# A change to a kernel

A Trainium2 kernel in raw Bass. Each change is traced through the code before it is run; then its result is given, and at the end why.

## The inputs

From the reference program:

~~~python
D_MODEL = 1024
BATCH = 1
SEQ = 1024
DEPTH = 2
GDN_HEADS = 4
GDN_HEAD_DIM = 128
GDN_WIDTH = GDN_HEADS * GDN_HEAD_DIM
GDN_CHUNK = 64
SHORT_CONV = 4
SSD_HEADS = 8
SSD_HEAD_DIM = 64
SSD_WIDTH = SSD_HEADS * SSD_HEAD_DIM
SSD_GROUPS = 2
SSD_STATE = 128
SSD_CHUNK = 64
SSD_XBC = SSD_WIDTH + 2 * SSD_GROUPS * SSD_STATE
HY_SPLITS = (GDN_WIDTH, GDN_WIDTH, GDN_WIDTH, GDN_WIDTH, GDN_HEADS, GDN_HEADS, SSD_WIDTH, SSD_XBC, SSD_HEADS)
HY_IN = sum(HY_SPLITS)
HY_OUT = GDN_WIDTH + SSD_WIDTH
NSA_HEADS = 16
NSA_KV_GROUPS = 2
NSA_HEAD_DIM = 64
NSA_KV = NSA_KV_GROUPS * NSA_HEAD_DIM
CMP_BLOCK = 32
CMP_STRIDE = 16
CMP_HIDDEN = 256
SEL_BLOCK = 64
SEL_TOPK = 6
WINDOW = 512
Q_BLOCK = 64
NSA_SPLITS = (NSA_HEADS * NSA_HEAD_DIM,) + (NSA_KV,) * 6 + (3 * NSA_HEADS,)
NSA_IN = sum(NSA_SPLITS)
NSA_OUT = NSA_HEADS * NSA_HEAD_DIM
D_FF = 256 * ((8 * D_MODEL // 3 + 255) // 256)
FFN_CONV = 3
EPS = 1e-6
SEL_FORCE = 1e9
kernel_name = 'hybrid_gdn_ssd_nsa_convffn'
~~~

The reference program's inputs, by name, type and shape:

~~~text
x: float32 [1, 1024, 1024]
norm_mix: float32 [2, 1024]
norm_ffn: float32 [2, 1024]
norm_final: float32 [1024]
hy_w_in: float32 [1, 1024, 3600]
gdn_conv: float32 [1, 4, 1536]
gdn_a_log: float32 [1, 4]
gdn_dt_bias: float32 [1, 4]
gdn_norm: float32 [1, 128]
ssd_conv: float32 [1, 4, 1024]
ssd_conv_bias: float32 [1, 1024]
ssd_a_log: float32 [1, 8]
ssd_dt_bias: float32 [1, 8]
ssd_d: float32 [1, 8]
ssd_norm: float32 [1, 512]
hy_w_out: float32 [1, 1024, 1024]
nsa_w_in: float32 [1, 1024, 1840]
cmp_pos_k: float32 [1, 32, 64]
cmp_w1_k: float32 [1, 2048, 256]
cmp_w2_k: float32 [1, 256, 64]
cmp_pos_v: float32 [1, 32, 64]
cmp_w1_v: float32 [1, 2048, 256]
cmp_w2_v: float32 [1, 256, 64]
nsa_w_out: float32 [1, 1024, 1024]
ffn_w_up: float32 [2, 1024, 5632]
ffn_conv: float32 [2, 3, 5632]
ffn_conv_bias: float32 [2, 5632]
ffn_w_down: float32 [2, 2816, 1024]
~~~

## The kernel

This version passes the check below. Parts that the changes do not touch are left out, as marked.

~~~python
import concourse.bass as bass
from concourse import mybir
from contextlib import ExitStack
UPTO = 99
def hybrid_nsa_program(nc, x, norm_mix, norm_ffn, norm_final, hy_w_in, gdn_conv, gdn_a_log, gdn_dt_bias,
                       gdn_norm, ssd_conv, ssd_conv_bias, ssd_a_log, ssd_dt_bias, ssd_d, ssd_norm, hy_w_out,
                       nsa_w_in, cmp_pos_k, cmp_w1_k, cmp_w2_k, cmp_pos_v, cmp_w1_v, cmp_w2_v, nsa_w_out,
                       ffn_w_up, ffn_conv, ffn_conv_bias, ffn_w_down, out):
    f32, f32r, i32 = mybir.dt.float32, mybir.dt.float32r, mybir.dt.int32
    ALU, ACT, AX = mybir.AluOpType, mybir.ActivationFunctionType, mybir.AxisListType
    P = 128
    SEQ, DM = x.shape[1], x.shape[2]
    MT = DM // P
    TT = SEQ // P
    HALF = 512
    EPS = 1e-6
    GH, SH = 4, 8
    NH = GH + SH
    DFF = ffn_w_down.shape[1]
    FT = DFF // P
    GROUPS = [(0, 8), (8, 7), (15, 7)]
    H16, DH, JH, NG = 16, 64, 8, 2
    NC = (SEQ - 32) // 16 + 1
    NB = SEQ // 64
    BIG = 1e30
    C_MIX, C_FFN, C_FIN, C_GCONV, C_SCONV, C_SBIAS = 0, 2 * MT, 4 * MT, 5 * MT, 5 * MT + 48, 5 * MT + 80
    C_FCONV = 128
    C_FBIAS = C_FCONV + 6 * 2 * FT
    C_SNORM = C_FBIAS + 4 * FT
    C_GNORM = C_SNORM + 4
    C_POS = 512
    U_QKV, U_ZA, U_XBC, U_ZB, U_HOUT = 0, 12, 16, 24, 28
    U_FFN = [36, 126]
    U_NSA, U_NOUT = 104, 118
    ctx = ExitStack()
    with ctx:
        def sb(name, shape, dt=f32):
            return ctx.enter_context(nc.sbuf_tensor(name, shape, dt))
        def sem(name):
            return ctx.enter_context(nc.semaphore(name))
        with nc.sbuf_tensor("YH", [P, MT, SEQ], f32r) as YH, nc.sbuf_tensor("YL", [P, MT, SEQ], f32r) as YL:
            pass
        Z = sb("Z", [P, 2 * MT, SEQ])
        H = sb("H", [P, MT, SEQ])
        HT = H[:, :, :].rearrange("p m (a n) -> p (m a) n", a=2)
        WR = sb("WR", [P, 2, MT, P])
        WH = sb("WH", [P, 2, MT, P], f32r)
        WL = sb("WL", [P, 2, MT, P], f32r)
        with nc.sbuf_tensor("MH", [P, 8, SEQ], f32r) as MH, nc.sbuf_tensor("ML", [P, 8, SEQ], f32r) as ML:
            pass
        X = sb("X", [P, 19, SEQ])
        XF = X[:, :, :].rearrange("p m n -> p (m n)")
        PTF = sb("PTF", [P, C_POS + 32])
        IDENT, ONES = sb("IDENT", [P, P]), sb("ONES", [P, P])
        UT = sb("UT", [P, P])
        GWH, GWL = sb("GWH", [P, MT, 48], f32r), sb("GWL", [P, MT, 48], f32r)
        ALOG, DTB, DSK = sb("ALOG", [P, NH]), sb("DTB", [P, NH]), sb("DSK", [P, 4])
        EPSC = sb("EPSC", [P, 2])
        SM = sb("SM", [P, 12, 96])
        SMF = SM[:, :, :].rearrange("p k n -> p (k n)")
        GATE = SMF[:, 384:768].rearrange("p (c n) -> p c n", c=TT)
        BB = SMF[:, 0:2 * TT * NB].rearrange("p (i b) -> p i b", b=NB)
        W2K = SMF[:, 768:1024].rearrange("p (f n) -> p f n", f=2)
        W2V = SMF[:, 1024:1152].rearrange("p (f n) -> p f n", f=2)
        SLOPE = sb("SLOPE", [P, H16])
        STAT = sb("STAT", [P, 3, 8])
        QSC = sb("QSC", [P, MT])
        CST = sb("CST", [P, 2, 3, JH])
        ZF = Z[:, :, :].rearrange("p m n -> p (m n)")
        KS2, KW2 = (14, 15), (16, 17)
        W1 = [ZF[:, i * 4096:(i + 1) * 4096].rearrange("p (l n) -> p l n", l=16) for i in range(2)]
        KV2 = [Z[:, 8 + 2 * i:10 + 2 * i, :] for i in range(2)]
        BLK = [ZF[:, (12 + 2 * i) * SEQ:(12 + 2 * i) * SEQ + 16 * NG * NC].rearrange("p (l g n) -> p l g n", l=16, g=NG)
               for i in range(2)]
        H1 = X[:, 9, 0:4 * NG * NC].rearrange("p (f n) -> p f n", f=4)
        KCM = X[:, 18, 0:NG * NC].rearrange("p (g n) -> p g n", g=NG)
        VCM = X[0:NC, 18, 128:256].rearrange("p (g n) -> p g n", g=NG)
        NDC = ZF[:, 0:TT * NC].rearrange("p (c n) -> p c n", c=TT)
        TRI = ZF[:, 2320:2320 + NB * NB].rearrange("p (i j) -> p i j", i=NB)
        NDW, NDB = X[:, 18, 256:896], ZF[:, 2944:2944 + SEQ]
        IMPP = ZF[:, 640:640 + 16 * 65].rearrange("p (i n) -> p i n", i=16)
        VI, MUL, ADD = [ZF[:, 1680 + i * 128:1808 + i * 128].rearrange("p (c b) -> p c b", c=TT) for i in range(3)]
        IMP = ZF[:, 2064:2320].rearrange("p (i b) -> p i b", b=NB)
        SELB = [ZF[:, 640 + i * 9 * P:640 + (i + 1) * 9 * P] for i in range(2)]
        PTR = [ZF[:, (4 + 2 * i) * SEQ:(6 + 2 * i) * SEQ] for i in range(2)]
        RGT, REQ = [PTR[i][:, 1280:1280 + 512].rearrange("p (c i j) -> p c i j", c=2, i=NB) for i in range(2)]
        CPN = PTR[0][:, 1280:1280 + JH * NC].rearrange("p (h n) -> p h n", h=JH)
        SR = [X[:, 8, :], X[:, 9, :], X[:, 10, :], X[:, 12, :]]
        OACC = Z[:, 8:16, :]
        VS, VW = 11, 13
        slopes = [2.0 ** (-8.0 * (h + 1) / H16) for h in range(H16)]
        OPENING = JH // 2
        cmp_order = [(2, g * JH, qt) for g in range(NG) for qt in reversed(range(TT))]
        long_windows = [(1, g * JH + 2 * m, qt) for g in range(NG) for qt in (7, 6, 5, 4) for m in range(4)]
        short_windows = [(1, g * JH + 2 * m, qt) for g in range(NG) for m in range(4) for qt in (3, 0, 2, 1)]
        steps = long_windows[:OPENING] + cmp_order[:1]
        at_ = OPENING
        for i in range(NG * TT):
            n_ = 1 if 2 <= i < 2 + OPENING else 2
            steps += cmp_order[i + 1:i + 2] + long_windows[at_:at_ + n_]
            at_ += n_
        first_select = [len(steps) // 2 + 4, len(steps) + 2]
        steps += short_windows
        SELECTED = len(steps)
        couples = [(g, c, TT - 1 - c) for g in range(NG) for c in range(TT // 2)]
        steps += [(0, g * JH + 2 * m, qt) for g, qa, qb in couples for m in range(JH // 2) for qt in (qb, qa)]
        PER_COUPLE = JH
        cmp_no = [sum(1 for st in steps[:p] if st[0] == 2) for p in range(len(steps) + 1)]
        def keys_of(qt, b):
            return (0, qt + 1) if b == 0 else (max(qt - 4, 0), min(qt, 4) + 1)
        pair_groups = [0]
        for b_, h_, qt_ in steps:
            pair_groups.append(pair_groups[-1] + (2 if b_ == 2 else (2 * keys_of(qt_, b_)[1] + 3) // 4))
        def selected_bias(p):
            b, h, qt = steps[p]
            at = 0 if qt < TT // 2 else TT - 1 - qt + 1
            return SELB[((p - SELECTED) // PER_COUPLE) % 2][:, at * P:(at + qt + 1) * P]
        def scores_of(p):
            return SR[(2 * p) % 4][:, 0:JH * NC].rearrange("p (h n) -> p h n", h=JH)
        MHF, MLF = [t[:, :, :].rearrange("p m n -> p (m n)") for t in (MH, ML)]
        LV = X[:, 18, 0:7 * P].rearrange("p (l n) -> p l n", l=7)
        LT = X[:, 18, 7 * P:8 * P]
        GWR = SMF[:, 0:MT * 48].rearrange("p (k n) -> p k n", k=MT)
        XI = SMF[:, 9 * 96:9 * 96 + 2 * P].rearrange("p (a n) -> p a n", a=2).bitcast(i32)
        PS = ctx.enter_context(nc.psum_tensor("PS", [P, 8, HALF], f32))
        PSF = PS[:, :, :].rearrange("p b n -> p (b n)")
        def ps_pair(a):
            return PSF[:, (4 + 2 * a) * HALF:(6 + 2 * a) * HALF]
        def X2(ap, k):
            return ap[:, k * SEQ:(k + 1) * SEQ]
        def out_tile(k):
            return 8 + k
        def gemm_ps(slot):
            return PSF[:, slot * 1024:slot * 1024 + 1024]
        xt_scratch = nc.dram_tensor("xt_scratch", [P, MT * SEQ], f32).ap()
# ... lines 136 to 168 left out
        def small(k, heads=NH):
            return SM[:, k, 0:TT * heads].rearrange("p (c h) -> p c h", c=TT)
        BETA, GAM, EGT, EL, EGL, DTT, GG = (small(k) for k in range(7))
        T0_, T1_, T2_, T3_ = (small(k) for k in range(7, 11))
        BEG = small(11, GH)
        GP = X[:, 17, 0:TT * 16].rearrange("p (c n) -> p c n", c=TT)
        def chunk(c):
            return slice(c * P, (c + 1) * P)
        def heads4(ap):
            return ap.rearrange("p (h n) -> p h n", h=4)
        def heads8(ap):
            return ap.rearrange("p (h n) -> p h n", h=8)
        def head(ap, h):
            return ap[:, h * P:(h + 1) * P]
        A_, DT_, EG_, BM_, M_, MT_, KBG_ = [], [], [], [], [], [], []
        QKT_, KD_, VB_, QD_ = [], [], [], []
# ... lines 185 to 196 left out
        U_, S_ = X[:, 16, 0:512], X[:, 16, 512:1024]
        def lv(pair, l, p):
            return 12 * pair + 2 * (l - 1) + p + 1
        def lm(pair, l, p):
            return 10 * pair + 2 * (l - 1) + p + 1
        def lb(pair, l, p):
            return 14 * pair + 2 * l + p + 1
        HF = H[:, :, :].rearrange("p m n -> p (m n)")
        W8_, EG8_ = [HF[:, 0:1024], HF[:, 1024:2048]], [HF[:, 2048:3072], HF[:, 3072:4096]]
        XD_ = [HT[:, 8], HT[:, 9]]
        XE_ = [HT[:, 10], HT[:, 11]]
        BT_ = [HT[:, 12], HT[:, 13]]
        HS_, HD_ = HT[:, 14], HT[:, 15]
# ... lines 210 to 234 left out
        def _(sp):
# ... lines 236 to 240 left out
            def load(n, slot, src):
                if not isinstance(n, int) or n >= 2:
                    sp.wait_ge(w_split, n - 1)
                sp.dma_start(WR[:, slot, 0:src.shape[1], :], src).then_inc(w_loaded[slot], 16)
            def columns(n0, w, col0, count):
                for u in range(count):
                    load(n0 + u, u % 2, w[:, :, col0 + u * P:col0 + (u + 1) * P])
# ... lines 248 to 278 left out
            if UPTO >= 4:
# ... lines 280 to 297 left out
                for d in range(2):
                    sp.dma_start(W2K[:, :, d * 64:d * 64 + 64], cmp_w2_k[0].rearrange("(f p) n -> p f n", p=P)).then_inc(w2_loaded, 16)
                sp.dma_start(W2V, cmp_w2_v[0].rearrange("(f p) n -> p f n", p=P)).then_inc(w2_loaded, 16)
                columns(U_NOUT, nsa_w_out[0].rearrange("(k p) n -> p k n", p=P), 0, MT)
            if UPTO >= 5:
# ... lines 303 to 313 left out
        def _(pool):
            n_chain = [0]
            def link(ins):
                n_chain[0] += 1
                ins.then_inc(pool_chain, 1)
                pool.wait_ge(pool_chain, n_chain[0])
# ... lines 320 to 327 left out
            def split(n, slot, k, loads):
                pool.wait_ge(w_loaded[slot], loads)
                if not isinstance(n, int) or n >= 2:
                    pool.wait_ge(gemm_done, n - 1)
                pool.tensor_tensor(WH[:, slot, 0:k, :], WR[:, slot, 0:k, :], ONES[:, :].unsqueeze(1).broadcast_to([P, k, P]),
                                   ALU.mult).then_inc(w_hi, 1)
                pool.wait_ge(w_hi, n + 1)
                pool.tensor_tensor(WL[:, slot, 0:k, :], WR[:, slot, 0:k, :], WH[:, slot, 0:k, :].bitcast(f32),
                                   ALU.subtract).then_inc(w_split, 1)
            def splits(n0, count, k=MT):
                for n in range(n0, n0 + count):
                    split(n, n % 2, k, 16 * (n // 2 + 1))
            def loop_splits(n0, pairs, k):
                with pool.Fori(0, pairs) as j:
                    for s in range(2):
                        split(j * 2 + (n0 + s), s, k, j * 16 + 16 * (n0 // 2 + 1))
            def gate_split(loads, count):
                pool.wait_ge(gw_loaded, loads)
                link(pool.tensor_copy(GWH[:, :, 0:count], GWR[:, :, 0:count]))
                pool.tensor_tensor(GWL[:, :, 0:count], GWR[:, :, 0:count], GWH[:, :, 0:count].bitcast(f32),
                                   ALU.subtract).then_inc(gw_split, 1)
            def y_lower(r, y0):
                for m in range(MT):
                    pool.wait_ge(yh_ready, r * MT + m + 1)
                    pool.tensor_tensor(YL[:, m, :], X[:, 17 + m % 2, :], YH[:, m, :].bitcast(f32),
                                       ALU.subtract).then_inc(y_ready, 1)
# ... lines 354 to 359 left out
            def prep(c):
                p = c % 2
                pool.wait_ge(dec_ready, 2 * c + 1)
                pool.tensor_tensor(heads4(A_[p]), heads4(A_[p]), LT.unsqueeze(1).broadcast_to([P, GH, P]),
                                   ALU.mult).then_inc(dmask, 1)
                pool.wait_ge(dec_ready, 2 * c + 2)
                pool.tensor_tensor(heads4(DT_[p]), heads4(DT_[p]), UT[:, :].unsqueeze(1).broadcast_to([P, GH, P]),
                                   ALU.mult).then_inc(tmask, 1)
                pool.wait_ge(eg_ready, c + 1)
                if c >= 2:
                    pool.wait_ge(o_ready, c - 1)
                pool.tensor_tensor(heads4(QD_[p]), qv[:, :, chunk(c)], heads4(EG_[p]), ALU.mult).then_inc(qd_ready, 1)
# ... lines 372 to 417 left out
            def ffn_splits(l, norm_no, y0):
                n0 = U_FFN[l]
                splits(n0, 2)
                y_lower(norm_no, y0)
                for first, count in GROUPS:
                    skip = 1 if first == 0 else 0
                    loop_splits(n0 + 2 * skip, count - skip, MT)
                    loop_splits(n0 + 2 * count, MT // 2, count)
                    n0 += 2 * count + MT
# ... lines 427 to 436 left out
            for m in range(MT):
                for part in range(2):
                    pool.wait_ge(slopes_ready, 2 * m + part + 1)
                    pool.memset(QSC[64 * part:64 * part + 64, m:m + 1], DH ** -0.5 / slopes[2 * m + part]).then_inc(slopes_ready, 1)
            pool.wait_ge(slopes_ready, 1 + H16)
            pool.wait_ge(slopes_ready, 1 + H16)
# ... lines 443 to 457 left out
            pool.iota(VI[0:64], pattern=[[-2, TT], [1, NB]], base=0, channel_multiplier=0,
                      allow_small_or_imprecise_dtypes=True).then_inc(ndc_ready, 1)
            pool.wait_ge(ndc_ready, 1)
            pool.iota(VI[64:P], pattern=[[-2, TT], [1, NB]], base=-1, channel_multiplier=0,
                      allow_small_or_imprecise_dtypes=True).then_inc(ndc_ready, 1)
            pool.wait_ge(ndc_ready, 2)
            link(pool.memset(TRI, 1.0))
            pool.affine_select(out=TRI, in_=TRI, compare_op=ALU.is_gt, fill=0.0, base=0,
                               pattern=[[1, NB], [-1, NB]], channel_multiplier=0).then_inc(ndc_ready, 1)
            link(pool.memset(IMPP, 0.0))
            link(pool.iota(NDB, pattern=[[1, SEQ]], base=-(SEQ - P), channel_multiplier=-1, allow_small_or_imprecise_dtypes=True))
            link(pool.affine_select(out=NDB, in_=NDB, compare_op=ALU.is_ge, fill=-BIG, base=SEQ - P,
                                    pattern=[[-1, SEQ]], channel_multiplier=1))
            for p, (b, h, qt) in enumerate(steps):
                if b == 2:
                    pool.wait_ge(c_sub, cmp_no[p] + 1)
                    pool.tensor_tensor(scores_of(p), scores_of(p), SLOPE[:, h:h + JH].unsqueeze(2).broadcast_to([P, JH, NC]),
                                       ALU.mult).then_inc(c_mul, 1)
            pool.wait_ge(bb_ready, NG * TT // 2)
            for c, (g, qa, qb) in enumerate(couples):
                if c >= 2:
# ... lines 479 to 492 left out
        def _(act):
            n_chain = [0]
            def link(ins):
                n_chain[0] += 1
                ins.then_inc(act_chain, 1)
                act.wait_ge(act_chain, n_chain[0])
            def norm(r, n0=None):
                for m in range(MT):
                    if n0 is None:
                        act.wait_ge(xt_used if m % 2 == 0 else xt_used_odd, m // 2 + 1)
                    else:
                        act.wait_ge(psum_free, n0 + m + 1)
                    if m >= 2:
                        act.wait_ge(sq_used, r * MT + m - 1)
                    act.activation(X[:, 16 + m % 2, :], H[:, m, :], ACT.Square).then_inc(sq_ready, 1)
                act.wait_ge(ss_ready, r + 1)
                act.activation(X[:, 16, :], PSF[:, 4 * HALF:6 * HALF], ACT.Sqrt, scale=1.0 / DM, bias=EPSC[:, 0:1]).then_inc(rt_ready, 1)
            def norm_upper(r):
                for m in range(MT):
                    act.wait_ge(yf_ready, r * MT + m + 1)
                    act.activation(YH[:, m, :], X[:, 17 + m % 2, :], ACT.Copy).then_inc(yh_ready, 1)
# ... lines 514 to 525 left out
            def conv_tap(n, tile, wcol, bcol):
                act.wait_ge(gemm_done, n + 1)
                bias = 0.0 if bcol is None else PTF[:, bcol:bcol + 1]
                act.activation(X[:, tile, :], gemm_ps(n % 2), ACT.Identity, scale=PTF[:, wcol:wcol + 1], bias=bias).then_inc(tap_ready, 1)
                act.wait_ge(psum_free, n + 1)
                act.activation(X[:, tile, :], X[:, tile, :], ACT.Silu).then_inc(conv_act, 1)
            for n in range(12):
# ... lines 533 to 540 left out
                if 3 <= n <= 10:
# ... lines 542 to 545 left out
                    s = float(128.0) if t < 4 else 1.0
                    act.activation(X2(HF, 4 + t % 2), ps_pair(t % 2), ACT.Sqrt, scale=s, bias=EPSC[:, 1:2] if t < 4 else EPSC[:, 0:1]).then_inc(cn_rt, 1)
            act.wait_ge(sm_v, 1)
            link(act.activation(T0_, T0_, ACT.Abs))
# ... lines 550 to 559 left out
            def prep(c):
                p = c % 2
                act.wait_ge(dif_ready, 2 * c + 1)
                act.activation(A_[p], A_[p], ACT.Exp, scale=-1.0).then_inc(dec_ready, 1)
                act.wait_ge(dif_ready, 2 * c + 2)
                act.activation(DT_[p], DT_[p], ACT.Exp).then_inc(dec_ready, 1)
                if c >= 2:
                    act.wait_ge(u_ready, c - 1)
                act.activation(EG_[p], PS[:, 4 + 3 * p, :], ACT.Exp).then_inc(eg_ready, 1)
# ... lines 569 to 663 left out
            for u in range(14):
                n = U_NSA + u
                act.wait_ge(gemm_done, n + 1)
                act.activation(X[:, u, 0:HALF], gemm_ps(n % 2)[:, 0:HALF], ACT.Copy, scale=QSC[:, u:u + 1] if u < MT else 1.0).then_inc(n_half, 1)
            act.wait_ge(gp_ready, 2)
            act.activation(GATE, PS[:, 4, 0:TT * 48].rearrange("p (c n) -> p c n", c=TT), ACT.Exp, scale=-1.0).then_inc(gate_e, 1)
            for i, t in enumerate((VS, VW)):
                act.wait_ge(v_t, i + 1)
                act.activation(X[:, t, :], gemm_ps(i), ACT.Copy).then_inc(v_sb, 1)
            for i in range(4):
                act.wait_ge(h1_ready, i + 1)
                act.wait_ge(k2_loaded, 16 * 16)
                act.activation(H1[:, i, :], PS[:, i, 0:NG * NC], ACT.Silu).then_inc(h1_sb, 1)
            def exp_step(p):
                b, h, qt = steps[p]
                if b == 2:
                    act.wait_ge(c_mul, cmp_no[p] + 1)
                    act.activation(scores_of(p), scores_of(p), ACT.Exp).then_inc(p_ready, 2)
                    return
                w = keys_of(qt, b)[1] * P
                for n in (2 * p, 2 * p + 1):
                    act.wait_ge(neg_ready, n + 1)
                    act.activation(SR[n % 4][:, 0:w], SR[n % 4][:, 0:w], ACT.Exp, scale=-1.0, bias=STAT[:, 0, n % 8:n % 8 + 1],
                                   accum_out=STAT[:, 1, n % 8:n % 8 + 1]).then_inc(p_ready, 1)
            def evacuate(p):
                b, h, qt = steps[p]
                tiles, rows = (JH, NC) if b == 2 else (2 * keys_of(qt, b)[1], P)
                if p >= 2:
                    act.wait_ge(pv_done, p - 1)
                for i, g in enumerate(range(pair_groups[p], pair_groups[p + 1])):
                    w = min(4, tiles - 4 * i) * P
                    act.wait_ge(tr_done, g + 1)
                    act.activation(PTR[p % 2][0:rows, i * 512:i * 512 + w], PS[0:rows, 4 + g % 2, 0:w], ACT.Copy).then_inc(pt_sb, 1)
# ... lines 697 to 714 left out
        def _(dve):
            n_chain = [0]
            def link(ins):
                n_chain[0] += 1
                ins.then_inc(dve_chain, 1)
                dve.wait_ge(dve_chain, n_chain[0])
            def norm_sums(r, m):
                if m == 0:
                    return
                dve.wait_ge(sq_ready, r * MT + m + 1)
                if m == 1:
                    dve.tensor_tensor(X[:, 18, :], X[:, 16, :], X[:, 17, :], ALU.add).then_inc(sq_used, 2)
                else:
                    ins = dve.tensor_tensor(X[:, 18, :], X[:, 18, :], X[:, 16 + m % 2, :], ALU.add)
                    ins.then_inc(sq_used, 1)
                dve.wait_ge(sq_used, r * MT + m + 1)
            def norm_apply(r, wcol, y0):
                dve.wait_ge(rt_ready, r + 1)
                link(dve.reciprocal(X[:, 16, :], X[:, 16, :]))
                for m in range(MT):
                    if m >= 2:
                        dve.wait_ge(y_ready, y0 + m - 1)
                    dve.scalar_tensor_tensor(out=X[:, 17 + m % 2, :], in0=H[:, m, :], scalar=PTF[:, wcol + m:wcol + m + 1],
                                             in1=X[:, 16, :], op0=ALU.mult, op1=ALU.mult).then_inc(yf_ready, 1)
# ... lines 739 to 751 left out
            def conv_taps(n, tile, wcol, stride):
                for d in range(1, 4):
                    if d == 1:
                        dve.wait_ge(tap_ready, conv_no[0] + 1)
                        conv_no[0] += 1
                    ins = dve.scalar_tensor_tensor(out=X[:, tile, d:], in0=gemm_ps(n % 2)[:, 0:SEQ - d],
                                                   scalar=PTF[:, wcol + (3 - d) * stride:wcol + (3 - d) * stride + 1],
                                                   in1=X[:, tile, d:], op0=ALU.mult, op1=ALU.add)
                    if d < 3:
                        link(ins)
                    else:
                        ins.then_inc(psum_free, 1)
# ... lines 764 to 788 left out
            dve.wait_ge(sm_a, 3)
            dve.tensor_scalar(T1_, T0_, 1.0, None, ALU.add).then_inc(sm_v, 1)
            link(dve.tensor_scalar(BETA[:, :, 0:GH], BETA[:, :, 0:GH], 1.0, None, ALU.add))
            link(dve.reciprocal(BETA[:, :, 0:GH], BETA[:, :, 0:GH]))
# ... lines 793 to 808 left out
            def early(c):
# ... lines 810 to 814 left out
                if c >= 2:
                    dve.wait_ge(bm_ready, lb(c // 2 - 1, 6, p))
                dve.tensor_scalar(A_[p], DT_[p], 0.0, None, ALU.max).then_inc(dif_ready, 1)
                dve.wait_ge(dif_ready, 2 * c + 1)
                dve.tensor_scalar(DT_[p], DT_[p], 0.0, None, ALU.min).then_inc(dif_ready, 1)
                dve.wait_ge(kt_ready, c + 1)
                dve.tensor_tensor(heads4(KBG_[p]), heads4(PS[:, 5, :]), BEG[:, c, :].unsqueeze(2).broadcast_to([P, GH, P]),
# ... lines 822 to 881 left out
            def prep_state(c):
# ... lines 883 to 888 left out
                dve.wait_ge(sbc_dif, c + 1)
                dve.tensor_scalar(W8, W8, 0.0, None, ALU.min).then_inc(sdt_raw, 1)
                dve.wait_ge(xtok_ready, c + 1)
                if c >= 2:
# ... lines 893 to 895 left out
            def weights_state(c):
                dve.wait_ge(cb_ready, c + 1)
                dve.wait_ge(sdt_mask, c + 1)
                for g in range(2):
                    w = heads4(W8_[c % 2][:, g * 512:(g + 1) * 512])
                    dve.tensor_tensor(w, w, PS[:, 2, g * P:(g + 1) * P].unsqueeze(1).broadcast_to([P, 4, P]),
                                      ALU.mult).then_inc(w_ready, 1)
# ... lines 903 to 929 left out
            def residual(n0, r, last):
                for m in range(MT):
                    n = n0 + m
                    dve.wait_ge(gemm_done, n + 1)
                    dve.tensor_tensor(H[:, m, :], H[:, m, :], gemm_ps(n % 2), ALU.add).then_inc(psum_free, 1)
                    if last and m >= 1:
                        norm_sums(r, m - 1)
                if last:
                    norm_sums(r, MT - 1)
            dve.wait_ge(restored, 16)
            residual(U_HOUT, 1, UPTO > 2)
            def ffn(l, norm_no, y0, last):
# ... lines 942 to 945 left out
                for first, count in GROUPS:
                    with dve.Fori(0, count) as j:
                        for s in range(2):
                            dve.wait_ge(f_tap, j * 2 + (2 * pairs + s + 1))
                            for d in (1, 2):
                                tap = C_FCONV + l * 6 * FT + (2 - d) * 2 * FT + s * FT + first
                                dve.scalar_tensor_tensor(out=X[:, 16 + s, d:], in0=gemm_ps(s)[:, 0:SEQ - d],
                                                         scalar=PTF[:, bass.ds(j + tap, 1)], in1=X[:, 16 + s, d:],
                                                         op0=ALU.mult, op1=ALU.add).then_inc(f_tap2 if d == 1 else psum_free, 1)
                                if d == 1:
                                    dve.wait_ge(f_tap2, j * 2 + (2 * pairs + s + 1))
# ... lines 957 to 979 left out
            for u in range(14):
                n = U_NSA + u
                dve.wait_ge(gemm_done, n + 1)
                dve.wait_ge(n_half, u + 1)
                dve.tensor_scalar(X[:, u, HALF:], gemm_ps(n % 2)[:, HALF:], QSC[:, u:u + 1] if u < MT else 1.0, None,
                                  ALU.mult).then_inc(psum_free, 1)
            dve.wait_ge(gate_e, 1)
            link(dve.tensor_scalar(GATE, GATE, 1.0, None, ALU.add))
            dve.reciprocal(GATE, GATE).then_inc(gate_ready, 1)
            dve.wait_ge(k2_loaded, 16 * 16)
            for i in range(2):
                for g in range(NG):
                    src = bass.AP(KV2[i].tensor, KV2[i].offset + g * SEQ, [list(KV2[i].ap[0]), [2, 16], [16, NC]])
                    dve.tensor_tensor(BLK[i][:, :, g, :], src, PTF[:, C_POS + 16 * i:C_POS + 16 * i + 16].unsqueeze(2).broadcast_to([P, 16, NC]),
                                      ALU.add).then_inc(blk_ready, 1)
            dve.wait_ge(kv_ready, 1)
            dve.tensor_copy(KCM, PS[:, 4, 0:NG * NC].rearrange("p (g n) -> p g n", g=NG)).then_inc(kv_sb, 1)
            dve.tensor_copy(VCM, PS[0:NC, 5, 0:P].rearrange("p (g n) -> p g n", g=NG)).then_inc(kv_sb, 1)
            dve.wait_ge(ndc_ready, 3)
            link(dve.tensor_scalar(MUL, VI, -1.0, None, ALU.is_lt))
            link(dve.tensor_scalar(ADD, VI, -1.0, 1e9, ALU.is_ge, ALU.mult))
            link(dve.tensor_scalar(VI, VI, 0.0, -2e9, ALU.is_gt, ALU.mult))
            link(dve.tensor_tensor(ADD, ADD, VI, ALU.add))
            link(dve.memset(MUL[:, :, 0:1], 0.0))
            link(dve.memset(ADD[:, :, 0:1], 1e9))
            def cmp_front(p):
                b, h, qt = steps[p]
                cs, top = scores_of(p), CST[:, cmp_no[p] % 2, 0, :]
                dve.wait_ge(sc_ready, 2 * p + 2)
                if p >= 2:
                    dve.wait_ge(tr_done, pair_groups[p - 1])
                    dve.wait_ge(imp_c, cmp_no[p - 1])
                dve.tensor_tensor(cs.rearrange("p (e h) n -> p e h n", e=2), PS[:, 0:4:2, 0:4 * NC].rearrange("p e (h n) -> p e h n", h=4),
                                  NDC[:, qt, :].unsqueeze(1).unsqueeze(1).broadcast_to([P, 2, 4, NC]), ALU.add).then_inc(neg_ready, 2)
                dve.wait_ge(neg_ready, 2 * p + 2)
                link(dve.tensor_reduce(out=top, in_=cs, op=ALU.max, axis=AX.X))
                link(dve.tensor_scalar(top, top, -1e20, None, ALU.max))
                dve.tensor_tensor(cs, cs, top.unsqueeze(2).broadcast_to([P, JH, NC]), ALU.subtract).then_inc(c_sub, 1)
            def cmp_back(p):
                b, h, qt = steps[p]
                cs, rs, scale = scores_of(p), CST[:, cmp_no[p] % 2, 1, :], CST[:, cmp_no[p] % 2, 2, :]
                dve.wait_ge(p_ready, 2 * p + 2)
                link(dve.tensor_reduce(out=rs, in_=cs, op=ALU.add, axis=AX.X))
                link(dve.tensor_scalar(rs, rs, 1e-30, None, ALU.max))
                link(dve.reciprocal(rs, rs))
                link(dve.tensor_tensor(scale.rearrange("p (m e) -> p e m", e=2), rs.rearrange("p (e m) -> p e m", e=2),
                                       GATE[:, qt, h:h + JH].rearrange("p (m e) -> p e m", e=2), ALU.mult))
                link(dve.tensor_tensor(CPN, cs, rs.unsqueeze(2).broadcast_to([P, JH, NC]), ALU.mult))
                dve.tensor_reduce(out=IMPP[:, (h // JH) * TT + qt, 1:1 + NC], in_=CPN.rearrange("p h n -> p n h"), op=ALU.add,
                                  axis=AX.X).then_inc(imp_c, 1)
# ... lines 1030 to 1043 left out
            def cols(g, t):
                return IMPP[:, g * TT:(g + 1) * TT, t:t + 4 * NB - 3:4]
            def importance(g):
                v = IMP[:, g * TT:(g + 1) * TT, :]
                dve.wait_ge(imp_c, (g + 1) * TT)
                link(dve.tensor_tensor(v, cols(g, 1), cols(g, 2), ALU.add))
                link(dve.tensor_tensor(v, v, cols(g, 3), ALU.add))
                link(dve.scalar_tensor_tensor(out=v, in0=v, scalar=2.0, in1=cols(g, 0), op0=ALU.mult, op1=ALU.add))
                link(dve.tensor_tensor(v, v, cols(g, 4), ALU.add))
                link(dve.tensor_tensor(v, v, MUL, ALU.mult))
                link(dve.tensor_tensor(v, v, ADD, ALU.add))
            def select(k, done):
                dve.wait_ge(imp_c, done)
                v = IMP[:, 2 * k:2 * k + 2, :]
                vi, vj = v.unsqueeze(3).broadcast_to([P, 2, NB, NB]), v.unsqueeze(2).broadcast_to([P, 2, NB, NB])
                link(dve.tensor_tensor(RGT, vj, vi, ALU.is_gt))
                link(dve.tensor_tensor(REQ, vj, vi, ALU.is_equal))
                link(dve.tensor_tensor(REQ, REQ, TRI.unsqueeze(1).broadcast_to([P, 2, NB, NB]), ALU.mult))
                link(dve.tensor_tensor(RGT, RGT, REQ, ALU.add))
                link(dve.tensor_reduce(out=v, in_=RGT, op=ALU.add, axis=AX.X))
                dve.tensor_scalar(BB[:, 2 * k:2 * k + 2, :], v, 5.5, -BIG, ALU.is_ge, ALU.mult).then_inc(bb_ready, 1)
            def bias_step(p):
                b, h, qt = steps[p]
                if b == 2:
                    cmp_front(p)
                    return
                w = keys_of(qt, b)[1] * P
                if b == 0:
                    dve.wait_ge(selb_ready, 2 * ((p - SELECTED) // PER_COUPLE) + 2)
                    bias = selected_bias(p)
                else:
                    dve.wait_ge(wb_ready, 1)
                    bias = NDW[:, 640 - w:640]
                for n in (2 * p, 2 * p + 1):
                    dve.wait_ge(sc_ready, n + 1)
                    if p >= 2:
                        dve.wait_ge(tr_done, pair_groups[p - 1])
                        dve.wait_ge(imp_c, cmp_no[p - 1])
                    dve.tensor_tensor_reduce(out=SR[n % 4][:, 0:w], in0=gemm_ps(n % 2)[:, 0:w], in1=bias, scale=-slopes[h + n % 2],
                                             scalar=3e38, op0=ALU.add, op1=ALU.min,
                                             accum_out=STAT[:, 0, n % 8:n % 8 + 1]).then_inc(neg_ready, 1)
            def out_step(p):
                b, h, qt = steps[p]
                if b == 2:
                    cmp_out(p)
                    return
                at = (2 * p) % 8
                dve.wait_ge(p_ready, 2 * p + 2)
                scale = STAT[:, 2, at:at + 2]
                link(dve.reciprocal(scale, STAT[:, 1, at:at + 2]))
                link(dve.tensor_tensor(scale, scale, GATE[:, qt, (1 + b) * H16 + h:(1 + b) * H16 + h + 2], ALU.mult))
                dve.wait_ge(pv_done, p + 1)
                if p >= 1:
                    dve.wait_ge(o_used, 2 * p)
                for i in range(2):
                    o = OACC[:, h // 2, qt * P + i * DH:qt * P + i * DH + DH]
                    if p < OPENING:
                        dve.tensor_scalar(o, PS[:, 6 + p % 2, i * DH:i * DH + DH], STAT[:, 2, at + i:at + i + 1], None,
                                          ALU.mult).then_inc(o_used, 1)
                        continue
                    dve.scalar_tensor_tensor(out=o, in0=PS[:, 6 + p % 2, i * DH:i * DH + DH], scalar=STAT[:, 2, at + i:at + i + 1], in1=o,
                                             op0=ALU.mult, op1=ALU.add).then_inc(o_used, 1)
            bias_step(0)
            for p in range(len(steps)):
                if p + 1 < len(steps):
                    bias_step(p + 1)
                if steps[p][0] == 2:
                    cmp_back(p)
                if p >= 1:
                    out_step(p - 1)
                for g in range(NG):
                    k, between = divmod(p - first_select[g], 4)
                    if k == 0 and between == 0:
                        importance(g)
                    if 0 <= k < TT // 2 and between == 1:
                        select(g * TT // 2 + k, cmp_no[p + 1])
            out_step(len(steps) - 1)
            for m in range(MT):
                dve.wait_ge(ot_hi, m + 1)
# ... lines 1123 to 1135 left out
        def _(pe):
            def unit(n, slot, k, hi, lo, first_of=None):
                pe.wait_ge(w_split, n + 1)
                if not isinstance(n, int) or n >= 2:
                    pe.wait_ge(psum_free, n - 1)
                for i in range(k):
                    if first_of is not None:
                        pe.wait_ge(y_ready, first_of + i + 1)
                    for w, y in ((WH, hi), (WH, lo), (WL, hi)):
                        for a in range(2):
                            ins = pe.matmul(PS[:, 2 * slot + a, :], w[:, slot, i, :], y[:, i, a * HALF:(a + 1) * HALF],
                                            start=(i == 0 and w is WH and y is hi), stop=(i == k - 1 and w is WL))
                ins.then_inc(gemm_done, 1)
            def units(n0, count, first_of=None):
                for u in range(count):
                    unit(n0 + u, u % 2, MT, YH, YL, first_of if u == 0 else None)
            def norm_sum(r):
                pe.wait_ge(sq_used, (r + 1) * MT)
                for a in range(2):
                    ins = pe.matmul(PS[:, 4 + a, :], ONES[:, :], X[:, 18, a * HALF:(a + 1) * HALF], start=True, stop=True)
                ins.then_inc(ss_ready, 1)
            pe.wait_ge(consts, 3)
            pe.wait_ge(par_loaded, 16 * len(par_pieces))
            for s, rows in enumerate((P, P, P, C_GNORM + 1 - 3 * P, 32)):
                ins = pe.transpose(PSF[:, 4 * HALF + s * P:4 * HALF + s * P + rows], X[0:rows, s, 0:P], IDENT[0:rows, 0:rows])
            ins.then_inc(par_t, 1)
            pe.wait_ge(x_loaded, 16 * TT)
            for m in range(MT):
                if m >= 2:
                    pe.wait_ge(xt_used if m % 2 == 0 else xt_used_odd, m // 2)
                for tt in range(TT):
                    ins = pe.transpose(gemm_ps(m % 2)[:, chunk(tt)], Z[:, tt, chunk(m)], IDENT[:, :])
# ... lines 1168 to 1184 left out
            def gate_columns(count, done):
                for tt in range(TT):
                    for i in range(MT):
                        for w, y in ((GWH, YH), (GWH, YL), (GWL, YH)):
                            ins = pe.matmul(PS[:, 4, tt * count:(tt + 1) * count], y[:, i, chunk(tt)], w[:, i, 0:count],
                                            start=(i == 0 and w is GWH and y is YH), stop=(i == MT - 1 and w is GWL))
                ins.then_inc(done, 1)
# ... lines 1192 to 1198 left out
            def each(out, lhs, rhs, done):
                for h in range(GH):
                    ins = pe.matmul(head(out, h), head(lhs, h), head(rhs, h), start=True, stop=True)
                ins.then_inc(done, 1)
# ... lines 1203 to 1380 left out
            gate_columns(48, gp_ready)
            for i, t in enumerate((VS, VW)):
                pe.wait_ge(psum_free, U_NSA + 14)
                for tt in range(TT):
# ... lines 1385 to 1388 left out
            for i in range(2):
                pe.wait_ge(blk_ready, 2 * i + 2)
                for f in range(2):
                    for l in range(16):
                        ins = pe.matmul(PS[:, 2 * i + f, 0:NG * NC], W1[i][:, l, f * P:(f + 1) * P],
                                        BLK[i][:, l].rearrange("p g n -> p (g n)"), start=(l == 0), stop=(l == 15))
                    ins.then_inc(h1_ready, 1)
            pe.wait_ge(h1_sb, 4)
            pe.wait_ge(w2_loaded, 48)
            pe.wait_ge(gate_e, 1)
            for f in range(2):
                pe.matmul(PS[:, 4, 0:NG * NC], W2K[:, f, :], H1[:, f, :], start=(f == 0), stop=(f == 1))
            for g in range(NG):
                for f in range(2):
                    ins = pe.matmul(PS[0:NC, 5, g * DH:(g + 1) * DH], H1[:, 2 + f, g * NC:(g + 1) * NC], W2V[:, f, :],
                                    start=(f == 0), stop=(f == 1))
            ins.then_inc(kv_ready, 1)
            def head_part(h):
                return slice(64 * (h % 2), 64 * (h % 2) + 64)
            def scores(p):
                b, h, qt = steps[p]
                if p >= 1:
                    pe.wait_ge(neg_ready, 2 * p)
                if b == 2:
                    for j in range(JH):
                        part = head_part(j)
                        ins = pe.matmul(PS[:, 2 * (j % 2), (j // 2) * NC:(j // 2 + 1) * NC], X[part, (h + j) // 2, chunk(qt)],
                                        KCM[part, h // JH, :], start=True, stop=True)
                    ins.then_inc(sc_ready, 2)
                    return
                first, tiles = keys_of(qt, b)
                kt = (KS2, KW2)[b][h // JH]
                for a in range(0, tiles * P, HALF):
                    e = min(tiles * P, a + HALF)
                    for i in range(2):
                        part = head_part(h + i)
                        ins = pe.matmul(gemm_ps(i)[:, a:e], X[part, h // 2, chunk(qt)], X[part, kt, first * P + a:first * P + e],
                                        start=True, stop=True)
                        if e == tiles * P:
                            ins.then_inc(sc_ready, 1)
            def turn(p):
                b, h, qt = steps[p]
                tiles = JH // 2 if b == 2 else keys_of(qt, b)[1]
                rows = NC if b == 2 else P
                for i, g in enumerate(range(pair_groups[p], pair_groups[p + 1])):
                    if g >= 2:
                        pe.wait_ge(pt_sb, g - 1)
                    for k in range(4 * i, min(4 * i + 4, 2 * tiles)):
                        j, t = divmod(k, tiles)
                        if t == 0:
                            pe.wait_ge(p_ready, 2 * p + j + 1)
                        src = scores_of(p)[:, (k % 2) * 4 + k // 2, :] if b == 2 else SR[(2 * p + j) % 4][:, t * P:(t + 1) * P]
                        ins = pe.transpose(PS[0:rows, 4 + g % 2, (k - 4 * i) * P:(k - 4 * i + 1) * P], src, IDENT[:, :])
                    ins.then_inc(tr_done, 1)
                    if p >= 1:
                        values(p - 1, i, pair_groups[p + 1] - pair_groups[p])
            def values(p, part, parts):
                b, h, qt = steps[p]
                g = h // JH
                if part == 0:
                    pe.wait_ge(pt_sb, pair_groups[p + 1])
                    if p >= 2:
                        pe.wait_ge(o_used, 2 * (p - 1))
                n = JH if b == 2 else 2 * keys_of(qt, b)[1]
                mine = range(n * part // parts, n * (part + 1) // parts)
                if b == 2:
                    for j in mine:
                        ins = pe.matmul(PS[:, 6 + p % 2, j * DH:(j + 1) * DH], PTR[p % 2][0:NC, j * P:(j + 1) * P], VCM[:, g, :],
                                        start=True, stop=True)
                else:
                    first, tiles = keys_of(qt, b)
                    for k in mine:
                        i, t = divmod(k, tiles)
                        ins = pe.matmul(PS[:, 6 + p % 2, i * DH:i * DH + DH], PTR[p % 2][:, k * P:(k + 1) * P],
                                        X[:, (VS, VW)[b], (first + t) * P + g * DH:(first + t) * P + g * DH + DH],
                                        start=(t == 0), stop=(t == tiles - 1))
                if part == parts - 1:
                    ins.then_inc(pv_done, 1)
            pe.wait_ge(kv_sb, 2)
            scores(0)
            for p in range(len(steps)):
                if p + 1 < len(steps):
                    scores(p + 1)
                turn(p)
            values(len(steps) - 1, 0, 1)
            pe.wait_ge(o_used, 2 * len(steps))
            for m in range(MT):
                if m >= 2:
# ... lines 1477 to 1496 left out
_INS = ["x", "norm_mix", "norm_ffn", "norm_final", "hy_w_in", "gdn_conv", "gdn_a_log", "gdn_dt_bias", "gdn_norm",
# ... lines 1498 to 1500 left out
_OUTS = [((1, 1024, 1024), "float32")]
def kernel(**inputs):
# ... lines 1503 to 1508 left out
    for name in _INS:
        a = _np.ascontiguousarray(inputs[name])
        arrays[f"in_{name}_dram"] = a
        args.append(nc.dram_tensor(f"in_{name}_dram", a.shape, _mybir.dt.from_np(a.dtype), kind="ExternalInput").ap())
    for i, (shape, dtype) in enumerate(_OUTS):
        dt = _mybir.dt.from_np(_np.dtype(dtype))
        args.append(nc.dram_tensor(f"out_{i}_dram", shape, dt, kind="ExternalOutput").ap())
# ... lines 1516 to 1519 left out
~~~

## The check

Each version is built for the chip and then run in the instruction-level simulator with its race detector on. The run must end, and the outputs must be finite and agree with the reference within bounds. A version can fail by a data race, a semaphore race, a deadlock, NaN or inf, wrong values, a read of memory that it has not written, or a refusal by the build. The simulator fills memory that was never written with NaN and refuses most reads of bytes that still belong to an earlier tile. The race detector takes semaphore waits and drains, with what follows from them, as order. Queue order serves between TensorE's matmuls and transposes, except in the row-tile case below; on another engine it does not order a compute instruction's write after an earlier compute instruction's read, whatever the distance. It also counts as data races, when nothing orders them, two engines on one PSUM bank and 32-partition quadrant, reads included; two matmuls from different row tiles of one tiling mode into one bank and quadrant; and two Pool instructions in which different Q7 cores both read or both write the same 16 partitions, the cores being counted from each operand's start partition. A wait on an engine's compute instruction covers its earlier compute instructions. Most reads of SBUF or PSUM bytes last written under another tensor's name are refused, padding included.

## Change 1, to the kernel above

~~~diff
--- before.py
+++ after.py
@@ -72,7 +72,7 @@
         KV2 = [Z[:, 8 + 2 * i:10 + 2 * i, :] for i in range(2)]
         BLK = [ZF[:, (12 + 2 * i) * SEQ:(12 + 2 * i) * SEQ + 16 * NG * NC].rearrange("p (l g n) -> p l g n", l=16, g=NG)
                for i in range(2)]
-        H1 = X[:, 9, 0:4 * NG * NC].rearrange("p (f n) -> p f n", f=4)
+        H1 = X[:, 12, 0:4 * NG * NC].rearrange("p (f n) -> p f n", f=4)
         KCM = X[:, 18, 0:NG * NC].rearrange("p (g n) -> p g n", g=NG)
         VCM = X[0:NC, 18, 128:256].rearrange("p (g n) -> p g n", g=NG)
         NDC = ZF[:, 0:TT * NC].rearrange("p (c n) -> p c n", c=TT)
@@ -90,17 +90,22 @@
         VS, VW = 11, 13
         slopes = [2.0 ** (-8.0 * (h + 1) / H16) for h in range(H16)]
         OPENING = JH // 2
-        cmp_order = [(2, g * JH, qt) for g in range(NG) for qt in reversed(range(TT))]
-        long_windows = [(1, g * JH + 2 * m, qt) for g in range(NG) for qt in (7, 6, 5, 4) for m in range(4)]
-        short_windows = [(1, g * JH + 2 * m, qt) for g in range(NG) for m in range(4) for qt in (3, 0, 2, 1)]
-        steps = long_windows[:OPENING] + cmp_order[:1]
-        at_ = OPENING
-        for i in range(NG * TT):
-            n_ = 1 if 2 <= i < 2 + OPENING else 2
-            steps += cmp_order[i + 1:i + 2] + long_windows[at_:at_ + n_]
-            at_ += n_
-        first_select = [len(steps) // 2 + 4, len(steps) + 2]
-        steps += short_windows
+        cmp_order = [(2, g * JH, qt) for g in range(NG) for qt in (7,0,6,1,5,2,4,3)]
+        waiting, steps = [], [(1, 2 * m, (7,0,6,1,5,2,4,3)[0]) for m in range(OPENING)]
+        for i, step in enumerate(cmp_order):
+            steps.append(step)
+            if i >= 1:
+                waiting += [(1, step[1] + 2 * m, step[2]) for m in range(JH // 2)]
+            if i == TT - 1:
+                group_done = len(steps)
+            for j in range(3):
+                if waiting:
+                    waiting.sort(key=lambda st: st[2])
+                    steps.append(waiting.pop(-1 if j != 1 else 0))
+        first_select = [group_done + 3, len(steps) + 2]
+        waiting.sort(key=lambda st: st[2])
+        while waiting:
+            steps.append(waiting.pop(-1 if len(steps) % 2 else 0))
         SELECTED = len(steps)
         couples = [(g, c, TT - 1 - c) for g in range(NG) for c in range(TT // 2)]
         steps += [(0, g * JH + 2 * m, qt) for g, qa, qb in couples for m in range(JH // 2) for qt in (qb, qa)]
@@ -992,16 +997,6 @@
                     src = bass.AP(KV2[i].tensor, KV2[i].offset + g * SEQ, [list(KV2[i].ap[0]), [2, 16], [16, NC]])
                     dve.tensor_tensor(BLK[i][:, :, g, :], src, PTF[:, C_POS + 16 * i:C_POS + 16 * i + 16].unsqueeze(2).broadcast_to([P, 16, NC]),
                                       ALU.add).then_inc(blk_ready, 1)
-            dve.wait_ge(kv_ready, 1)
-            dve.tensor_copy(KCM, PS[:, 4, 0:NG * NC].rearrange("p (g n) -> p g n", g=NG)).then_inc(kv_sb, 1)
-            dve.tensor_copy(VCM, PS[0:NC, 5, 0:P].rearrange("p (g n) -> p g n", g=NG)).then_inc(kv_sb, 1)
-            dve.wait_ge(ndc_ready, 3)
-            link(dve.tensor_scalar(MUL, VI, -1.0, None, ALU.is_lt))
-            link(dve.tensor_scalar(ADD, VI, -1.0, 1e9, ALU.is_ge, ALU.mult))
-            link(dve.tensor_scalar(VI, VI, 0.0, -2e9, ALU.is_gt, ALU.mult))
-            link(dve.tensor_tensor(ADD, ADD, VI, ALU.add))
-            link(dve.memset(MUL[:, :, 0:1], 0.0))
-            link(dve.memset(ADD[:, :, 0:1], 1e9))
             def cmp_front(p):
                 b, h, qt = steps[p]
                 cs, top = scores_of(p), CST[:, cmp_no[p] % 2, 0, :]
@@ -1104,7 +1099,18 @@
                     dve.scalar_tensor_tensor(out=o, in0=PS[:, 6 + p % 2, i * DH:i * DH + DH], scalar=STAT[:, 2, at + i:at + i + 1], in1=o,
                                              op0=ALU.mult, op1=ALU.add).then_inc(o_used, 1)
             bias_step(0)
+            dve.wait_ge(kv_ready, 1)
+            dve.tensor_copy(KCM, PS[:, 4, 0:NG * NC].rearrange("p (g n) -> p g n", g=NG)).then_inc(kv_sb, 1)
+            dve.tensor_copy(VCM, PS[0:NC, 5, 0:P].rearrange("p (g n) -> p g n", g=NG)).then_inc(kv_sb, 1)
             for p in range(len(steps)):
+                if p == OPENING - 2:
+                    dve.wait_ge(ndc_ready, 3)
+                    link(dve.tensor_scalar(MUL, VI, -1.0, None, ALU.is_lt))
+                    link(dve.tensor_scalar(ADD, VI, -1.0, 1e9, ALU.is_ge, ALU.mult))
+                    link(dve.tensor_scalar(VI, VI, 0.0, -2e9, ALU.is_gt, ALU.mult))
+                    link(dve.tensor_tensor(ADD, ADD, VI, ALU.add))
+                    link(dve.memset(MUL[:, :, 0:1], 0.0))
+                    link(dve.memset(ADD[:, :, 0:1], 1e9))
                 if p + 1 < len(steps):
                     bias_step(p + 1)
                 if steps[p][0] == 2:
@@ -1112,7 +1118,7 @@
                 if p >= 1:
                     out_step(p - 1)
                 for g in range(NG):
-                    k, between = divmod(p - first_select[g], 4)
+                    k, between = divmod(p - first_select[g], 3)
                     if k == 0 and between == 0:
                         importance(g)
                     if 0 <= k < TT // 2 and between == 1:
@@ -1394,15 +1400,6 @@
                                         BLK[i][:, l].rearrange("p g n -> p (g n)"), start=(l == 0), stop=(l == 15))
                     ins.then_inc(h1_ready, 1)
             pe.wait_ge(h1_sb, 4)
-            pe.wait_ge(w2_loaded, 48)
-            pe.wait_ge(gate_e, 1)
-            for f in range(2):
-                pe.matmul(PS[:, 4, 0:NG * NC], W2K[:, f, :], H1[:, f, :], start=(f == 0), stop=(f == 1))
-            for g in range(NG):
-                for f in range(2):
-                    ins = pe.matmul(PS[0:NC, 5, g * DH:(g + 1) * DH], H1[:, 2 + f, g * NC:(g + 1) * NC], W2V[:, f, :],
-                                    start=(f == 0), stop=(f == 1))
-            ins.then_inc(kv_ready, 1)
             def head_part(h):
                 return slice(64 * (h % 2), 64 * (h % 2) + 64)
             def scores(p):
@@ -1430,6 +1427,8 @@
                 b, h, qt = steps[p]
                 tiles = JH // 2 if b == 2 else keys_of(qt, b)[1]
                 rows = NC if b == 2 else P
+                if p == 0:
+                    pe.wait_ge(kv_sb, 2)
                 for i, g in enumerate(range(pair_groups[p], pair_groups[p + 1])):
                     if g >= 2:
                         pe.wait_ge(pt_sb, g - 1)
@@ -1440,8 +1439,12 @@
                         src = scores_of(p)[:, (k % 2) * 4 + k // 2, :] if b == 2 else SR[(2 * p + j) % 4][:, t * P:(t + 1) * P]
                         ins = pe.transpose(PS[0:rows, 4 + g % 2, (k - 4 * i) * P:(k - 4 * i + 1) * P], src, IDENT[:, :])
                     ins.then_inc(tr_done, 1)
-                    if p >= 1:
-                        values(p - 1, i, pair_groups[p + 1] - pair_groups[p])
+                    groups = pair_groups[p + 1] - pair_groups[p]
+                    if p >= 1 and groups <= 2:
+                        if i == groups - 1:
+                            values(p - 1, 0, 1)
+                    elif p >= 1:
+                        values(p - 1, i, groups)
             def values(p, part, parts):
                 b, h, qt = steps[p]
                 g = h // JH
@@ -1464,8 +1467,16 @@
                                         start=(t == 0), stop=(t == tiles - 1))
                 if part == parts - 1:
                     ins.then_inc(pv_done, 1)
-            pe.wait_ge(kv_sb, 2)
             scores(0)
+            pe.wait_ge(w2_loaded, 48)
+            pe.wait_ge(gate_e, 1)
+            for f in range(2):
+                pe.matmul(PS[:, 4, 0:NG * NC], W2K[:, f, :], H1[:, f, :], start=(f == 0), stop=(f == 1))
+            for g in range(NG):
+                for f in range(2):
+                    ins = pe.matmul(PS[0:NC, 5, g * DH:(g + 1) * DH], H1[:, 2 + f, g * NC:(g + 1) * NC], W2V[:, f, :],
+                                    start=(f == 0), stop=(f == 1))
+            ins.then_inc(kv_ready, 1)
             for p in range(len(steps)):
                 if p + 1 < len(steps):
                     scores(p + 1)
~~~

### Trace

1. Hunks in order.
- `H1` moves from X tile 9 to X tile 12 (columns 0:504).
- `steps` gets a new order of compressed (b=2) and window (b=1) steps; `first_select` changes.
- In DVE, the KCM/VCM copies (PS banks 4, 5, `kv_sb`) and the MUL/ADD/VI block (`ndc_ready`) leave their old place.
- They return after `bias_step(0)`, and at `p == OPENING - 2`.
- The select spacing goes from 4 to 3.
- In PE, the kv matmuls (banks 4, 5, `w2_loaded`, `gate_e`, `kv_ready`) move after `scores(0)`.
- `kv_sb` is now waited for in `turn(0)`; `values` is grouped differently when there are at most 2 groups.

2. H1 at X tile 12. Tile 12 is also `SR[3]`, and is written earlier as unit u=12. ACT writes H1 after `act.wait_ge(k2_loaded, 16 * 16)`. The KS2/KW2/KV2 loads are in omitted SP lines, but 8 transfers for KV2 and 8 for KS2/KW2 make exactly 16, so the wait fits all DMA readers of tiles 8, 9, 10 and 12. V transposes use tiles 11 and 13. Does `bias_step(0)` overwrite H1 while PE reads it? It writes n=0,1, which are `SR[0]`, `SR[1]` = tiles 8 and 9. That is why the move is needed. `SR[3]` is first written by `bias_step(1)`, after `dve.wait_ge(kv_ready, 1)`, which rides on the last matmul reading H1. Closed.

3. PE start. `pe.wait_ge(h1_sb, 4)` stays in front, so banks 0..3 have been drained by ACT before `scores(0)` writes them. `scores(0)` reads Q and KW2; their arrival follows from h1_sb, since ACT waited for k2_loaded, and from the earlier `psum_free` wait. Heads at partitions 0 and 64 go to `gemm_ps(0)` (banks 0, 1) and `gemm_ps(1)` (banks 2, 3), so the two row tiles never share a bank. The kv matmuls then write banks 4 and 5 behind `w2_loaded` 48 and `gate_e` 1, the latter meaning ACT has read the gate product from bank 4. Meanwhile DVE reads only banks 0..3.

4. Does anything touch banks 4/5 before DVE has copied them? `scores(1)` is a window step (1,2,7) using banks 0..3. It waits for `neg_ready` 2, supplied by `bias_step(0)`. `turn(0)` writes bank 4 only after `pe.wait_ge(kv_sb, 2)`. ACT evacuates bank 4 only after `tr_done` 1. No overlap.

5. Deadlock at the start? DVE: `bias_step(0)` needs `wb_ready` 1 and `sc_ready` 1, 2. `scores(0)` needs nothing later than h1_sb. PE then reaches `kv_ready` without DVE's help; DVE copies and gives `kv_sb`; PE goes on. NDW's producer and the `wb_ready` increment lie in omitted lines. Only a wait there on `kv_sb` could close a cycle, and no printed line shows one.

6. Moved DVE reads. KCM is X[18, 0:126], VCM 128:256, NDW 256:896: disjoint, so the copies after the NDW read are not a write over a read. `cmp_front` first runs as `bias_step(4)` in iteration p=3. The `ndc_ready` 3 wait comes at p=2, and it covers the earlier Pool work, NDC included. IMPP's memset precedes Pool's step loop and is linked; `cmp_back(4)` writes IMPP after ACT's exp, which follows `c_mul`. The first GATE read, in `out_step(0)`, comes after a `link`, whose wait covers the earlier GATE reciprocal. MUL/ADD are used first in `importance(0)`, with links between.

7. Schedule by hand. p=0..3: (1,0,7), (1,2,7), (1,4,7), (1,6,7). p=4: (2,0,7). `waiting` is empty at i=0, so p=5: (2,0,0). Then three windows of qt 0, and (2,0,6) at p=9. From i=1 on, each trip adds 4 and pops 3. After i=15: 4+16+45 = 65 steps, 15 left; SELECTED = 80. Formerly 4+16+28+32 = 80 as well, so the parity and SELB indices stay unchanged.

8. OACC initialisation. `if p < OPENING` writes without adding; those four steps are the same four tiles as formerly. Every other window enters `waiting` only after its own compressed step. The first compressed step remains (2,0,7) at p=4. `cmp_out` is partly left out, but any rule it can use on the first compressed step meets the same step and position. For g=1, i=8 is (2,8,7), and its windows enter then. Each tile gets each window once: 4 + 15·4 = 64.

9. Consecutive compressed steps are 4 and 5 only; the former order also had 4 and 5 adjacent. CST slots alternate by `cmp_no`, and the third compressed step is at 9, after `out_step(5)` at iteration 6. Their scores use `SR[0]` and `SR[2]`. Reuse waits for `tr_done` at `pair_groups[p-1]` and `imp_c` at `cmp_no[p-1]`; `cmp_back(p-2)` ran before, so no self-wait arises.

10. Select. group_done = 4+8+18 = 30, so `first_select[0]` = 33. The eighth compressed step is p=29, so `imp_c` 8 is already reached. Selects at 34, 37, 40, 43. `first_select[1]` = 67; selects at 68, 71, 74, 77, all before 80. Each waits for `imp_c` at `cmp_no[p+1]`, issued in the same iteration by `cmp_back(p)`. That also orders CPN's read before RGT overwrites it. `bias_step(80)` is called at p=79, after the eighth `bb_ready`.

11. Can PTR evacuation hit CPN/RGT/REQ at column 1280? Windows use at most 10·128 = 1280 columns, compressed steps 1024. Larger selected steps come only after SELB exists, hence after the last select. The aliases hold.

12. `values` regrouping. qt=0: 1 group; compressed: 2; qt≥4 windows: 3. For 1 or 2 groups `values(p-1, 0, 1)` is emitted once, so `pv_done` still rises once a step. For 3 or 4 groups nothing changes. Can delaying it stall? `turn(p)`, i=1, waits for `pt_sb` covering p-1's last group. `evacuate(p-1)` needs `pv_done` p-2, meaning `values(p-3)`, issued two turns before. ACT's `evacuate(p)` needs `values(p-2)`, issued in `turn(p-1)`. `out_step(p-1)` in DVE's iteration p needs `values(p-1)` in `turn(p)`, whose scores and exponentials came before. No cycle.

13. Same-bank accumulation in `values`: i=0 finishes its run before i=1 starts in bank 6+p%2. The Trainium skill says a starting matmul clears written bits, not data, so the finished half survives.

14. Weighing: no fault is met in printed lines. The riskiest new access is `bias_step(0)` running beside the kv matmuls: its slots are tiles 8 and 9, and `kv_ready` guards tile 12. The remaining doubt is the unseen `wb_ready` and `cmp_out` lines. A pass is forecast.

Verdict before the run: it passes the check (chance of passing: 88 in 100).

### Result

The version passed the check.

## Why change 1 passed

A near version failed with a data race:

~~~text
PsumBankConflict: PSUM bank conflict (core 0): PE WRITE(PS) and the earlier DVE READ(PS) both use PSUM bank 4, partitions 0-31, and nothing orders them: the earlier instruction is DVE instruction #690 and engine PE is only synchronized with DVE instructions through #689.
Prior Instruction I-5472 : DVE TensorCopy wait:S[nsa_kv_ready]>=1 out=[dt.float32@X_set+18432:[[19456, 128], [1, 126]]] in=[dt.float32@PS_set+2048:[[4096, 128], [1, 126]]]  update:S[nsa_kv_sb]++1
[cut]
~~~

From that version to this one:

~~~diff
--- before.py
+++ after.py
@@ -1408,5 +1408,4 @@
                     pe.wait_ge(neg_ready, 2 * p)
                 if b == 2:
-                    pe.wait_ge(kv_sb, 2)
                     for j in range(JH):
                         part = head_part(j)
@@ -1429,4 +1428,6 @@
                 tiles = JH // 2 if b == 2 else keys_of(qt, b)[1]
                 rows = NC if b == 2 else P
+                if p == 0:
+                    pe.wait_ge(kv_sb, 2)
                 for i, g in enumerate(range(pair_groups[p], pair_groups[p + 1])):
                     if g >= 2:
~~~

The change lets `scores(0)` and `bias_step(0)` run before the compressed keys and values are evacuated, so DVE's copies of KCM (bank 4) and VCM (bank 5) now sit beside PE's main loop. The risk is `turn(0)`: its first transposes go to `PS[0:rows, 4 + g % 2, ...]`, the same banks. The line that holds is `if p == 0: pe.wait_ge(kv_sb, 2)` at the head of `turn`; both copies increment `kv_sb`. Since `turn(0)` precedes `scores(4)`, the first reader of KCM, that wait also covers the KCM read. In the kernel before the change, the wait stood ahead of `scores(0)`.

The near version waited only in the `b == 2` branch of `scores`, first reached at `scores(4)`, after `turn(0)`. The message gives a PE write against the KCM copy, DVE #690, on bank 4, with PE synchronized only through #689. The PE write is a transpose of `turn(0)`: after the kv matmuls nothing else in PE writes bank 4 before `scores(2)` waits for `neg_ready` 4, which comes after the copies. #689, the instruction in front of the copy, is the last of `bias_step(0)`, known to PE through the `neg_ready` 2 that `scores(1)` waits for. The deciding rule is the check's, and the PSUM page of the Trainium skill states the same: two engines on one bank and quadrant must be ordered. H1 is safe in tile 12 because `SR[3]` is first written by `bias_step(1)`, after `kv_ready`.

On a chip. No chip run of this version is shown, and a pass in the simulator leaves that open.

The trace in hindsight. The forecast was right. Step 4 decided it: `turn(0)` writes bank 4 only after `kv_sb` 2, exactly what the near version lacked. Step 14 ranked `bias_step(0)` running beside the kv matmuls as the riskiest access instead; the tile 12 hazard is real and closed by `kv_ready`, but the failing run's message concerned bank 4.

Step 5 is false in "Only a wait there on `kv_sb` could close a cycle": a wait on `neg_ready` or `tr_done` before `wb_ready` would close one too.

Step 10 is false in "issued in the same iteration by `cmp_back(p)`" for every select but one: of the eight select positions only 37 is a compressed step. For the others the last `imp_c` was issued in an earlier iteration, so the conclusion stands.

Step 2's split of 8 and 8 transfers is a guess from left-out lines; 16*16 gives only 16 in total. Steps 3, 5, 6 and 8 also lean on left-out loads, `wb_ready`, NDC's producer and `cmp_out`. The pass settles these doubts for the simulator. The counts 80, 30, 33 and 67 recount correctly.

To carry over. When a PSUM evacuation is moved later to overlap with a loop, find the first PE write to the same banks, not just the first reader of the evacuated data, and check that a wait that covers the evacuation (on its own semaphore or on a later compute instruction of that engine, for example) comes before that write.
